# A change to a kernel

A Trainium2 kernel in Tile. Each change is traced through the code before it is run; then its result is given, and at the end why.

## The reference

~~~python
import jax, jax.numpy as jnp
from jax import lax
import numpy as np
D_MODEL = 1024
BATCH = 1
SEQ = 2048
DEPTH = 1
N_MIXERS = 4
EXPAND = 2
EXP_WIDTH = EXPAND * D_MODEL
CHUNK = 128
GM_HEADS = 8
GM_HEAD_DIM = EXP_WIDTH // GM_HEADS
CONV_WIDTH = 31
SHORT_CONV_WIDTH = 3
POOL_WINDOWS = (2, 4, 8, 16)
POOL_GROUP = EXP_WIDTH // len(POOL_WINDOWS)
EPS = 1e-6
N_GM = (DEPTH + 3) // N_MIXERS
N_CV = (DEPTH + 2) // N_MIXERS
N_SC = (DEPTH + 1) // N_MIXERS
N_PL = DEPTH // N_MIXERS
kernel_name = "hybrid_interleaved_conv_pool_gmlp_encoder"
def rmsnorm(x, g):
    xf = x.astype(jnp.float32)
    y = xf * lax.rsqrt(jnp.mean(xf * xf, axis=-1, keepdims=True) + EPS)
    return y.astype(x.dtype) * g
def layernorm(x, g, b):
    xf = x.astype(jnp.float32)
    mu = jnp.mean(xf, axis=-1, keepdims=True)
    xc = xf - mu
    y = xc * lax.rsqrt(jnp.mean(xc * xc, axis=-1, keepdims=True) + EPS)
    return y.astype(x.dtype) * g + b
def depthwise_conv(x, w, pad):
    return lax.conv_general_dilated(
        x, w[:, None, :], window_strides=(1,), padding=[(pad, pad)],
        dimension_numbers=("NWC", "WIO", "NWC"), feature_group_count=x.shape[-1])
def chunked_gmlp(h, w_in, ln_g, ln_b, sp_w, sp_b, w_out):
    bsz, seq, _ = h.shape
    u, v, z = jnp.split(h @ w_in, 3, axis=-1)
    u = jax.nn.gelu(u)
    v = layernorm(jax.nn.gelu(v), ln_g, ln_b)
    v = v.reshape(bsz, seq // CHUNK, CHUNK, GM_HEADS, GM_HEAD_DIM)
    v = jnp.einsum("hpq,bnqhc->bnphc", sp_w, v) + sp_b.T[None, None, :, :, None]
    v = v.reshape(bsz, seq, EXP_WIDTH)
    return (u * v * jax.nn.silu(z)) @ w_out
def conformer_conv(h, w_in, dw_w, dw_b, ln_g, ln_b, w_out):
    a, g, z = jnp.split(h @ w_in, 3, axis=-1)
    y = a * jax.nn.sigmoid(g)
    y = depthwise_conv(y, dw_w, CONV_WIDTH // 2) + dw_b
    y = jax.nn.silu(layernorm(y, ln_g, ln_b))
    return (y * jax.nn.silu(z)) @ w_out
def short_gated_conv(h, w_in, conv_w, w_out):
    bg, cg, v, z = jnp.split(h @ w_in, 4, axis=-1)
    y = bg * depthwise_conv(cg * v, conv_w, SHORT_CONV_WIDTH // 2)
    return (y * jax.nn.silu(z)) @ w_out
def multiscale_pool(h, w_in, pool_w, pool_b, scale, w_out):
    p, z = jnp.split(h @ w_in, 2, axis=-1)
    bsz, seq, _ = p.shape
    pf = p.astype(jnp.float32)
    cs = jnp.concatenate([jnp.zeros((bsz, 1, EXP_WIDTH), jnp.float32),
                          jnp.cumsum(pf, axis=1)], axis=1)
    t = jnp.arange(seq)
    outs = []
    for gi, w in enumerate(POOL_WINDOWS):
        sl = slice(gi * POOL_GROUP, (gi + 1) * POOL_GROUP)
        lo = jnp.clip(t - w // 2, 0, seq - 1)
        hi = jnp.clip(t + w - 1 - w // 2, 0, seq - 1)
        csg = cs[..., sl]
        win_sum = jnp.take(csg, hi + 1, axis=1) - jnp.take(csg, lo, axis=1)
        mean = win_sum / (hi - lo + 1).astype(jnp.float32)[None, :, None]
        d = (mean - pf[..., sl]).astype(p.dtype)
        outs.append(d @ pool_w[gi] + pool_b[gi])
    y = jnp.concatenate(outs, axis=-1) * scale
    return (y * jax.nn.silu(z)) @ w_out
def setup_inputs(seed: int = 0) -> dict:
    key = jax.random.key(seed)
    ks = iter(jax.random.split(key, 40))
    nrm = lambda shape, s: jax.random.normal(next(ks), shape, jnp.float32) * s
    D, E = D_MODEL, EXP_WIDTH
    return {
        "x": nrm((BATCH, SEQ, D), 1.0),
        "c": nrm((BATCH, D), 1.0),
        "norm_g": 1.0 + nrm((DEPTH, D), 0.02),
        "ada_w": nrm((DEPTH, D, 3 * D), 0.5 * D ** -0.5),
        "ada_b": nrm((DEPTH, 3 * D), 0.02),
        "gm_w_in": nrm((N_GM, D, 3 * E), D ** -0.5),
        "gm_ln_g": 1.0 + nrm((N_GM, E), 0.02),
        "gm_ln_b": nrm((N_GM, E), 0.02),
        "gm_sp_w": nrm((N_GM, GM_HEADS, CHUNK, CHUNK), CHUNK ** -0.5),
        "gm_sp_b": 1.0 + nrm((N_GM, GM_HEADS, CHUNK), 0.02),
        "gm_w_out": nrm((N_GM, E, D), E ** -0.5),
        "cv_w_in": nrm((N_CV, D, 3 * E), D ** -0.5),
        "cv_dw_w": nrm((N_CV, CONV_WIDTH, E), CONV_WIDTH ** -0.5),
        "cv_dw_b": nrm((N_CV, E), 0.02),
        "cv_ln_g": 1.0 + nrm((N_CV, E), 0.02),
        "cv_ln_b": nrm((N_CV, E), 0.02),
        "cv_w_out": nrm((N_CV, E, D), E ** -0.5),
        "sc_w_in": nrm((N_SC, D, 4 * E), D ** -0.5),
        "sc_conv_w": nrm((N_SC, SHORT_CONV_WIDTH, E), SHORT_CONV_WIDTH ** -0.5),
        "sc_w_out": nrm((N_SC, E, D), E ** -0.5),
        "pl_w_in": nrm((N_PL, D, 2 * E), D ** -0.5),
        "pl_w": nrm((N_PL, len(POOL_WINDOWS), POOL_GROUP, POOL_GROUP), POOL_GROUP ** -0.5),
        "pl_b": nrm((N_PL, len(POOL_WINDOWS), POOL_GROUP), 0.02),
        "pl_scale": 1.0 + nrm((N_PL, E), 0.1),
        "pl_w_out": nrm((N_PL, E, D), E ** -0.5),
        "final_g": 1.0 + nrm((D,), 0.02),
    }
def reference(x, c, norm_g, ada_w, ada_b,
              gm_w_in, gm_ln_g, gm_ln_b, gm_sp_w, gm_sp_b, gm_w_out,
              cv_w_in, cv_dw_w, cv_dw_b, cv_ln_g, cv_ln_b, cv_w_out,
              sc_w_in, sc_conv_w, sc_w_out,
              pl_w_in, pl_w, pl_b, pl_scale, pl_w_out,
              final_g):
    c_act = jax.nn.silu(c)
    for i in range(DEPTH):
        kind, j = i % N_MIXERS, i // N_MIXERS
        mod = c_act @ ada_w[i] + ada_b[i]
        shift, scale, gate = jnp.split(mod, 3, axis=-1)
        h = rmsnorm(x, norm_g[i]) * (1.0 + scale[:, None, :]) + shift[:, None, :]
        if kind == 0:
            y = chunked_gmlp(h, gm_w_in[j], gm_ln_g[j], gm_ln_b[j],
                             gm_sp_w[j], gm_sp_b[j], gm_w_out[j])
        elif kind == 1:
            y = conformer_conv(h, cv_w_in[j], cv_dw_w[j], cv_dw_b[j],
                               cv_ln_g[j], cv_ln_b[j], cv_w_out[j])
        elif kind == 2:
            y = short_gated_conv(h, sc_w_in[j], sc_conv_w[j], sc_w_out[j])
        else:
            y = multiscale_pool(h, pl_w_in[j], pl_w[j], pl_b[j], pl_scale[j], pl_w_out[j])
        x = x + gate[:, None, :] * y
    return rmsnorm(x, final_g)
_first_inputs = setup_inputs
def setup_inputs(seed=0):
    import zlib
    import numpy as np
    out = dict(_first_inputs(seed))
    spreads = {}
    factors = {'norm_g': 8.0,
     'ada_b': 3.457,
     'gm_ln_g': 8.0,
     'gm_ln_b': 8.0,
     'gm_sp_b': 8.0,
     'final_g': 2.807}
    for name, (base, spread) in spreads.items():
        noise = np.random.default_rng([zlib.crc32(name.encode()), seed]).standard_normal(out[name].shape)
        drawn = base * np.exp(spread * noise) if base else spread * noise
        out[name] = __import__('jax').numpy.asarray(drawn.astype(out[name].dtype))
    for name, factor in factors.items():
        out[name] = (out[name] * factor).astype(out[name].dtype)
    return out
_narrow_inputs = setup_inputs
def setup_inputs(seed=0):
    out = dict(_narrow_inputs(seed))
    wider = {'gm_ln_g': 4.5, 'gm_ln_b': 4.44, 'gm_sp_b': 4.64, 'final_g': 3.28}
    for name, times in wider.items():
        mean = out[name].mean()
        out[name] = (mean + times * (out[name] - mean)).astype(out[name].dtype)
    return out
_drawn_inputs = setup_inputs
def setup_inputs(seed=0):
    import zlib
    import numpy as np
    out = dict(_drawn_inputs(seed))
    spreads = {}
    factors = {}
    for name, (base, spread) in spreads.items():
        noise = np.random.default_rng([zlib.crc32(name.encode()), seed]).standard_normal(out[name].shape)
        drawn = base * np.exp(spread * noise) if base else spread * noise
        out[name] = __import__('jax').numpy.asarray(drawn.astype(out[name].dtype))
    for name, factor in factors.items():
        out[name] = (out[name] * factor).astype(out[name].dtype)
    return out
~~~

## The kernel

This version passes the check below.

~~~python
from contextlib import ExitStack
import concourse.bass as bass
import concourse.tile as tile
from concourse import mybir
from concourse.masks import make_identity
from concourse._compat import with_exitstack
F32 = mybir.dt.float32
F32R = mybir.dt.float32r
BF16 = mybir.dt.bfloat16
AF = mybir.ActivationFunctionType
ALU = mybir.AluOpType
PSUM = bass.MemoryType.PSUM
DRAM = bass.MemoryType.DRAM
P = 128
EPS = 1e-6
@with_exitstack
def kernel_body(
    ctx: ExitStack,
    tc: tile.TileContext,
    x: bass.AP,
    c: bass.AP,
    norm_g: bass.AP,
    ada_w: bass.AP,
    ada_b: bass.AP,
    w_in: bass.AP,
    ln_g: bass.AP,
    ln_b: bass.AP,
    sp_w: bass.AP,
    sp_b: bass.AP,
    w_out: bass.AP,
    final_g: bass.AP,
    out: bass.AP,
):
    nc = tc.nc
    T, D = x.shape
    E = w_out.shape[0]
    H = sp_w.shape[0]
    NB = 2
    TB = T // NB
    HT = TB // 2
    NCH = TB // P
    KD = D // P
    KH = KD // 2
    KE = E // P
    FU = E // H
    FB = 512
    NDB = D // FB
    const = ctx.enter_context(tc.tile_pool(name="const", bufs=1))
    spool = ctx.enter_context(tc.tile_pool(name="spool", bufs=1))
    wraw = ctx.enter_context(tc.tile_pool(name="wraw", bufs=2))
    whp = ctx.enter_context(tc.tile_pool(name="whp", bufs=4))
    wlp = ctx.enter_context(tc.tile_pool(name="wlp", bufs=4))
    cp = ctx.enter_context(tc.tile_pool(name="cp", bufs=15))
    small = ctx.enter_context(tc.tile_pool(name="small", bufs=2))
    acc = ctx.enter_context(tc.tile_pool(name="acc", bufs=6, space=PSUM))
    aux = ctx.enter_context(tc.tile_pool(name="aux", bufs=2, space=PSUM))
    dram = ctx.enter_context(tc.tile_pool(name="dram", bufs=1, space=DRAM))
    def acc_bank(name):
        return acc.tile([P, 512], F32, tag="acc", name=name)
    def aux_bank(name):
        return aux.tile([P, 512], F32, tag="aux", name=name)
    v_dram = [dram.tile([P, NCH, FU], F32, name=f"v_dram{j}") for j in range(H)]
    g_dram = [[dram.tile([P, TB], F32, name=f"g_dram{b}_{e}") for e in range(KE)] for b in range(NB)]
    h_dram = [dram.tile([P, TB], F32, name=f"h_dram{k}") for k in range(KD)]
    gate_dram = dram.tile([1, D], F32, name="gate_dram")
    addt_dram = dram.tile([P, KE, P], F32, name="addt_dram")
    ident = const.tile([P, P], F32, name="ident")
    make_identity(nc, ident)
    ones = const.tile([P, P], F32, name="ones")
    nc.vector.memset(ones, 1.0)
    mhalf = const.tile([P, NCH], F32, name="mhalf")
    nc.vector.memset(mhalf, -0.5)
    mscale = const.tile([P, KD], F32, name="mscale")
    mshift = const.tile([P, KD], F32, name="mshift")
    c_act = const.tile([P, KD], F32, name="c_act")
    lncols = const.tile([P, 2 * KE], F32, name="lncols")
    R_LG, R_LB = 0, KE
    spT = const.tile([P, H, P], F32, name="spT")
    wq = {
        "v": w_in[:, E:2 * E].rearrange("(k p) f -> p k f", p=P),
        "u": w_in[:, 0:E].rearrange("(k p) f -> p k f", p=P),
        "z": w_in[:, 2 * E:3 * E].rearrange("(k p) f -> p k f", p=P),
    }
    ada_v = ada_w.rearrange("(k p) n -> p k n", p=P)
    def rstd_of(ss, n, name):
        r = small.tile([P, n], F32, tag="rstd", name=name)
        m = small.tile([P, n], F32, tag="rstd_in", name=name + "_m")
        nc.vector.tensor_scalar(m, ss, 1.0 / D, EPS, op0=ALU.mult, op1=ALU.add)
        nc.gpsimd.tensor_tensor(r, m, mhalf[:, :n], op=ALU.pow)
        return r
    def normalize_x(xt, name, on_act=False):
        sq = c_tile(f"sq_{name}", (P, D), BF16)
        ss = small.tile([P, 1], F32, tag="ss", name=f"ss_{name}")
        nc.scalar.activation(sq, xt, AF.Square, accum_out=ss)
        r = rstd_of(ss, 1, f"r_{name}")
        if on_act:
            nc.scalar.activation(xt, xt, AF.Copy, scale=r)
        else:
            nc.vector.tensor_scalar(xt, xt, r, None, op0=ALU.mult)
    def split(hi, lo, src):
        nc.scalar.activation(hi, src, AF.Copy)
        nc.vector.tensor_tensor(lo, src, hi.bitcast(F32), op=ALU.subtract)
    def split_w(src, name, shape=(P, KH, P)):
        hi = whp.tile(list(shape), F32R, tag="hi", name=f"hi_{name}")
        lo = wlp.tile(list(shape), F32R, tag="lo", name=f"lo_{name}")
        split(hi, lo, src)
        return hi, lo
    def mm3(ps, sh, sl, mh, ml, first, last):
        nc.tensor.matmul(ps, lhsT=sh, rhs=mh, start=first, stop=False)
        nc.tensor.matmul(ps, lhsT=sh, rhs=ml, start=False, stop=False)
        nc.tensor.matmul(ps, lhsT=sl, rhs=mh, start=False, stop=last)
    def c_tile(name, shape=(P, HT), dt=F32):
        return cp.tile(list(shape), dt, tag="c", name=name)
    A11, A12, A22, S1, S2, S3, S4 = range(7)
    S = [[None] * KH for _ in range(7)]
    def s_slot(i, k, part, dt, name, shape=(P, HT)):
        return spool.tile(list(shape), dt, tag=f"s{part}{i}_{k}", name=name)
    def put(b, i, k, src):
        hi = s_slot(i, k, "h", F32R, f"sh_{b}_{i}_{k}")
        lo = s_slot(i, k, "l", F32R, f"sl_{b}_{i}_{k}")
        split(hi, lo, src)
        S[i][k] = (hi, lo)
    def comb(b, i, k, p, q, op, t=None):
        if t is None:
            t = c_tile(f"st_{b}_{i}_{k}")
        nc.vector.tensor_tensor(t, p, q, op=op)
        put(b, i, k, t)
        return t
    R_C, R_G, R_SH, R_SC, NR = 0, KD, 2 * KD, 3 * KD, 4 * KD
    NF = 6
    def mod_load(pool, j):
        if j % 3 == 2:
            aw = pool.tile([P, 2, KD, P], F32, tag="aw", name=f"aw_{j}")
        else:
            aw = wraw.tile([P, 2, KD, P], F32, tag="raw", name=f"aw_{j}")
        for s in range(2):
            nc.sync.dma_start(aw[:, s], ada_v[:, :, s * D + j * P:s * D + (j + 1) * P])
        return aw
    def mod_sum(j, aw):
        am = s_slot(A22, j % KH, "hl"[j // KH], F32, f"am_{j}", (P, 2, 2, P))
        for k in range(KD):
            a, ck = am[:, k % 2], c_act[:, k:k + 1]
            if k < 2:
                nc.scalar.activation(a, aw[:, :, k, :], AF.Copy, scale=ck)
            else:
                nc.vector.scalar_tensor_tensor(a, aw[:, :, k, :], ck, a, op0=ALU.mult, op1=ALU.add)
            if k == 3:
                yield None
        nc.vector.tensor_tensor(am[:, 0], am[:, 0], am[:, 1], op=ALU.add)
        pm = aux_bank(f"pm_{j}")
        for s in (1, 0):
            nc.tensor.matmul(
                pm[:, s:s + 1], lhsT=am[:, 0, s, :], rhs=ones[:, 0:1], start=True, stop=True
            )
        yield pm
    def mod_cols(cols, j, pm):
        nc.vector.tensor_tensor(
            mscale[:, j:j + 1], pm[:, 1:2], cols[:, R_SC + j:R_SC + j + 1], op=ALU.add
        )
        nc.vector.tensor_scalar(
            mscale[:, j:j + 1], mscale[:, j:j + 1], 1.0, cols[:, R_G + j:R_G + j + 1],
            op0=ALU.add, op1=ALU.mult,
        )
        nc.vector.tensor_tensor(
            mshift[:, j:j + 1], pm[:, 0:1], cols[:, R_SH + j:R_SH + j + 1], op=ALU.add
        )
    def modulate(out, src, k):
        nc.scalar.activation(
            out, src, AF.Identity, bias=mshift[:, k:k + 1], scale=mscale[:, k:k + 1]
        )
    def load_half(pool, m):
        tiles = []
        for ch in range(HT // P):
            xt = pool.tile([P, D], F32, tag="x", name=f"x_{m}_{ch}", bufs=4)
            t0 = m * HT + ch * P
            nc.sync.dma_start(xt, x[t0:t0 + P, :])
            tiles.append(xt)
        return tiles
    def transpose_half(tiles, m, k, bank):
        ps = bank(f"psx_{m}_{k}")
        for ch, xt in enumerate(tiles):
            nc.tensor.transpose(ps[:, ch * P:(ch + 1) * P], xt[:, k * P:(k + 1) * P], ident)
        return ps
    def first_load(k):
        src = w_in[k * P:(k + 1) * P, E:E + NF * FU].rearrange("p (j f) -> p j f", f=FU)
        pieces = []
        for i, (j0, j1) in enumerate(((0, 4), (4, NF))):
            raw = s_slot(S1 if k < KH else S2, k % KH, "hl"[i], F32, f"wf_{k}_{i}", (P, j1 - j0, P))
            nc.sync.dma_start(raw, src[:, j0:j1, 0:P])
            pieces.append(raw)
        return pieces
    def first_split(k, pieces):
        ws = []
        for i, raw in enumerate(pieces):
            n = raw.shape[1]
            hi = whp.tile([P, n, P], F32R, tag="hi", name=f"hi_wf_{k}_{i}")
            lo = wlp.tile([P, n, P], F32R, tag="lo", name=f"lo_wf_{k}_{i}")
            nc.scalar.activation(hi, raw, AF.Copy)
            nc.vector.tensor_tensor(lo, raw, hi.bitcast(F32), op=ALU.subtract)
            ws += [(hi[:, j, :], lo[:, j, :]) for j in range(n)]
        return ws
    class Unit:
        def __init__(self, b, kind, j):
            self.b, self.kind, self.j = b, kind, j
            self.name = f"{b}_{kind}_{j}"
            self.c1 = self.c11 = self.c12 = self.u2 = self.raw = None
            self.eng = nc.gpsimd if kind == "v" else nc.vector
            self.func = AF.Silu if kind == "z" else AF.Gelu_apprx_tanh
        def load(self):
            raw = wraw.tile([P, KD, FU], F32, tag="raw", name=f"raw_{self.name}")
            nc.sync.dma_start(raw, wq[self.kind][:, :, self.j * FU:(self.j + 1) * FU])
            self.raw = raw
            self.b11, self.b12 = raw[:, 0:KH, 0:P], raw[:, 0:KH, P:FU]
            self.b21, self.b22 = raw[:, KH:KD, 0:P], raw[:, KH:KD, P:FU]
        def prod(self, i, w, name):
            hi, lo = w
            ps = acc_bank(f"{name}_{self.name}")
            for k in range(KH):
                mm3(ps, hi[:, k, :], lo[:, k, :], *S[i][k], k == 0, k == KH - 1)
            return ps
        def tile(self, name):
            return c_tile(f"{name}_{self.name}")
        def finish(self, t):
            nc.scalar.activation(t, t, self.func)
        def add(self, ps, t, out=None):
            nc.vector.tensor_tensor(t if out is None else out, ps, t, op=ALU.add)
        def p1(self, ps=None):
            if ps is None:
                w = split_w(self.b11, f"b11_{self.name}")
                ps = self.prod(A11, w, "p1")
            self.c1 = self.tile("c1")
            nc.scalar.activation(self.c1, ps, AF.Copy)
        def t1(self):
            self.eng.tensor_tensor(self.b11, self.b12, self.b11, op=ALU.subtract)
        def p5(self):
            n = self.name
            w = split_w(self.b11, f"t1_{n}")
            nc.vector.tensor_tensor(self.b11, self.b22, self.b11, op=ALU.subtract)
            self.ps5 = self.prod(S1, w, "p5")
        def p6(self):
            n = self.name
            w = split_w(self.b11, f"t2_{n}")
            nc.vector.tensor_tensor(self.b11, self.b21, self.b11, op=ALU.subtract)
            self.eng.tensor_tensor(self.b12, self.b22, self.b12, op=ALU.subtract)
            ps = self.prod(S2, w, "p6")
            if self.c11 is None:
                self.u2 = self.tile("u2")
            else:
                self.u2 = self.c1
            self.u4 = self.tile("u4")
            self.add(ps, self.c1, self.u2)
            self.add(self.ps5, self.u2, self.u4)
        def p3(self):
            w = split_w(self.b22, f"b22_{self.name}")
            ps = self.prod(S4, w, "p3")
            self.c12 = self.tile("c12")
            self.add(ps, self.u4, self.c12)
            self.finish(self.c12)
        def p7(self):
            w = split_w(self.b12, f"t3_{self.name}")
            ps = self.prod(S3, w, "p7")
            self.c22 = self.tile("c22") if self.c12 is None else self.u4
            self.add(ps, self.u4, self.c22)
            self.finish(self.c22)
            self.add(ps, self.u2)
        def p4(self):
            w = split_w(self.b11, f"t4_{self.name}")
            ps = self.prod(A22, w, "p4")
            self.add(ps, self.u2)
            self.finish(self.u2)
        def p2(self, ps=None, tile=None):
            if ps is None:
                w = split_w(self.b21, f"b21_{self.name}")
                ps = self.prod(A12, w, "p2")
            if tile is not None:
                self.c11 = tile
            else:
                self.c11 = self.tile("c11") if self.u2 is None else self.c1
            self.add(ps, self.c1, self.c11)
            self.finish(self.c11)
        def parts(self):
            return {(0, 0): self.c11, (0, 1): self.c12, (1, 0): self.u2, (1, 1): self.c22}
    def after_v(u, m, f, ct, stats):
        n = f"{u.name}_{m}_{f}"
        ps = aux_bank(f"psv_{n}")
        for i in range(HT // P):
            nc.tensor.transpose(ps[:, i * P:(i + 1) * P], ct[:, i * P:(i + 1) * P], ident)
        vt = c_tile(f"vt_{n}", (P, HT // P, P))
        nc.scalar.activation(vt, ps.rearrange("p (i f) -> p i f", f=P), AF.Copy)
        c0 = m * (HT // P)
        for i in range(HT // P):
            nc.vector.bn_stats(stats[:, c0 + i, 2 * u.j + f, :], vt[:, i, :])
        nc.sync.dma_start(
            v_dram[u.j][:, c0:c0 + HT // P, f * P:(f + 1) * P], vt
        )
    def load_v(b, j, mv, lr):
        vt = vp.tile([P, NCH, FU], F32, tag="v", name=f"vn_{b}_{j}")
        nc.sync.dma_start(vt, v_dram[j])
        for ch in range(NCH):
            nc.vector.tensor_scalar(
                vt[:, ch, :], vt[:, ch, :], mv[:, ch, 0:1], lr[:, ch:ch + 1],
                op0=ALU.subtract, op1=ALU.mult,
            )
        at = vp.tile([P, 2, P], F32, tag="at", name=f"at_{b}_{j}")
        nc.sync.dma_start(at, addt_dram[:, 2 * j:2 * j + 2, :])
        return vt, at
    def after_u(u, m, f, vt, at):
        cb = 2 * u.j + f
        n = f"{u.name}_{m}_{f}"
        pm = aux_bank(f"pmix_{n}")
        for i in range(NCH // 2):
            nc.tensor.matmul(
                pm[:, i * P:(i + 1) * P],
                lhsT=vt[:, m * (NCH // 2) + i, f * P:(f + 1) * P], rhs=spT[:, u.j, :],
                start=True, stop=True,
            )
        t = c_tile(f"t_{n}", (P, NCH // 2, P))
        nc.vector.scalar_tensor_tensor(
            t, pm.rearrange("p (n t) -> p n t", t=P), lncols[:, R_LG + cb:R_LG + cb + 1],
            at[:, f:f + 1, :].broadcast_to([P, NCH // 2, P]), op0=ALU.mult, op1=ALU.add,
        )
        ct = u.parts()[m, f]
        nc.vector.tensor_tensor(ct, ct, t.rearrange("p n t -> p (n t)"), op=ALU.mult)
    def after_z(u, uu, m, f):
        ct = u.parts()[m, f]
        nc.vector.tensor_tensor(ct, uu.parts()[m, f], ct, op=ALU.mult)
        nc.sync.dma_start(g_dram[u.b][2 * u.j + f][:, m * HT:(m + 1) * HT], ct)
    def prepare_ln():
        lrows = c_tile("lrows", (P, P))
        nc.sync.dma_start(lrows[0:KE, :], ln_g.rearrange("o (k p) -> (o k) p", p=P))
        nc.sync.dma_start(lrows[KE:2 * KE, :], ln_b.rearrange("o (k p) -> (o k) p", p=P))
        ps = aux_bank("ps_lrows")
        nc.tensor.transpose(ps[:, :2 * KE], lrows[:2 * KE, :], ident[:2 * KE, :2 * KE])
        nc.vector.tensor_copy(lncols, ps[:, :2 * KE])
    def prepare_spatial(g):
        sp_sb = c_tile(f"sp_sb_{g}", (P, 4, P))
        nc.sync.dma_start(sp_sb, sp_w[4 * g:4 * g + 4].rearrange("h p q -> p h q"))
        spb = c_tile(f"spb_{g}", (P, 4, P))
        nc.sync.dma_start(
            spb,
            sp_b[4 * g:4 * g + 4].rearrange("(o h) p -> o h p", o=1).broadcast_to([P, 4, P]),
        )
        ps = aux_bank(f"ps_sp_{g}")
        for i in range(4):
            nc.tensor.transpose(ps[:, i * P:(i + 1) * P], sp_sb[:, i, :], ident)
        nc.vector.tensor_copy(
            spT[:, 4 * g:4 * g + 4, :], ps.rearrange("p (h q) -> p h q", q=P)
        )
        ps = aux_bank(f"ps_rs_{g}")
        nc.tensor.matmul(ps, lhsT=ones, rhs=spT[:, 4 * g:4 * g + 4, :], start=True, stop=True)
        at = vp.tile([P, 4, 2, P], F32, tag="v", name=f"addt_{g}")
        for i in range(4):
            for f in range(2):
                cb = (4 * g + i) * 2 + f
                nc.vector.scalar_tensor_tensor(
                    at[:, i, f, :], ps[:, i * P:(i + 1) * P],
                    lncols[:, R_LB + cb:R_LB + cb + 1], spb[:, i, :],
                    op0=ALU.mult, op1=ALU.add,
                )
        nc.sync.dma_start(
            addt_dram[:, 8 * g:8 * g + 8, :], at.rearrange("p h f q -> p (h f) q")
        )
    def prepare_gate(n, gate_sum):
        k, db = divmod(n, NDB)
        sl = slice(db * FB, (db + 1) * FB)
        gw = c_tile(f"gw_{n}", (P, FB))
        nc.sync.dma_start(gw, ada_v[:, k, 2 * D + db * FB:2 * D + (db + 1) * FB])
        ck = c_act[:, k:k + 1]
        if k == 0:
            nc.vector.tensor_scalar(gate_sum[:, sl], gw, ck, None, op0=ALU.mult)
        else:
            nc.vector.scalar_tensor_tensor(
                gate_sum[:, sl], gw, ck, gate_sum[:, sl], op0=ALU.mult, op1=ALU.add
            )
    def finish_gate(gate_sum):
        for b in range(NDB):
            ps = aux_bank(f"ps_gate_{b}")
            sl = slice(b * FB, (b + 1) * FB)
            grow = c_tile(f"grow_{b}")
            nc.sync.dma_start(grow[0:1, :], ada_b[:, 2 * D + b * FB:2 * D + (b + 1) * FB])
            nc.tensor.matmul(ps, lhsT=ones, rhs=gate_sum[:, sl], start=True, stop=True)
            nc.vector.tensor_tensor(grow[0:1, :], ps[0:1, :], grow[0:1, :], op=ALU.add)
            nc.sync.dma_start(gate_dram[:, sl], grow[0:1, :])
    def prepare_h(tp):
        xt = vp.tile([P, 2, D], F32, tag="v", name=f"x_1_{tp}")
        t0 = TB + tp * 2 * P
        nc.sync.dma_start(xt, x[t0:t0 + 2 * P, :].rearrange("(i p) d -> p i d", p=P))
        for i in range(2):
            normalize_x(xt[:, i, :], f"1_{tp}_{i}", True)
        for k2 in range(KD // 2):
            ps = aux_bank(f"psh_{tp}_{k2}")
            ht = c_tile(f"ht_{tp}_{k2}", (P, 2, 2 * P))
            for kk in range(2):
                k = 2 * k2 + kk
                for i in range(2):
                    nc.tensor.transpose(
                        ps[:, (2 * kk + i) * P:(2 * kk + i + 1) * P],
                        xt[:, i, k * P:(k + 1) * P], ident,
                    )
            for kk in range(2):
                k = 2 * k2 + kk
                modulate(ht[:, kk, :], ps[:, 2 * kk * P:2 * (kk + 1) * P], k)
                nc.sync.dma_start(h_dram[k][:, tp * 2 * P:(tp + 1) * 2 * P], ht[:, kk, :])
    NT = 6
    def out_load(b, n):
        q, e = divmod(n, KE)
        if e % 2 == 0:
            pair = wraw.tile([P, 2, D], F32, tag="raw", name=f"wr_{b}_{n}")
            nc.sync.dma_start(
                pair, w_out[e * P:(e + 2) * P, :].rearrange("(i p) d -> p i d", p=P)
            )
            out_pairs[0] = pair
        gr = c_tile(f"gr_{b}_{n}")
        nc.sync.dma_start(gr, g_dram[b][e][:, q * HT:(q + 1) * HT])
        return out_pairs[0][:, e % 2, :], gr
    out_pairs = [None]
    def out_split(b, n, raw, held=None):
        wr, gr = raw
        name = f"{b}_{n}"
        if held is None:
            gh, gl = c_tile(f"gh_{name}", dt=F32R), c_tile(f"gl_{name}", dt=F32R)
            split(gh, gl, gr)
            ws = [
                split_w(wr[:, db * FB:(db + 1) * FB], f"o{db}_{name}", (P, FB))
                for db in range(NDB)
            ]
            return gh, gl, ws
        t = []
        for m in range(held * 6, held * 6 + 6):
            t.append(s_slot(m // 8, m % 8 // 2, "hl"[m % 2], F32R, f"held_{m}"))
        split(t[0], t[1], gr)
        ws = [(t[2], t[3]), (t[4], t[5])]
        for db in range(NDB):
            split(*ws[db], wr[:, db * FB:(db + 1) * FB])
        return t[0], t[1], ws
    stats = const.tile([P, NCH, KE, 6], F32, name="stats")
    mv = const.tile([P, NCH, 2], F32, name="mv")
    lm = const.tile([P, NCH], F32, name="lm")
    lr = const.tile([P, NCH], F32, name="lr")
    def layer_norm():
        for ch in range(NCH):
            nc.vector.bn_aggr(mv[:, ch, :], stats[:, ch])
        nc.vector.tensor_scalar(lm, mv[:, :, 1], EPS, None, op0=ALU.add)
        nc.gpsimd.tensor_tensor(lr, lm, mhalf, op=ALU.pow)
    gate_sum = None
    for b in range(NB):
        order = range(H) if b else [*range(NF, H), *range(NF)]
        units = [Unit(b, "v", j) for j in order]
        for j in range(H):
            units += [Unit(b, "u", j), Unit(b, "z", j)]
        done = set()
        def after_c11(u):
            after_v(u, 0, 0, u.c11, stats)
            done.add((u.j, 0, 0))
        if b == 0:
            with tc.tile_pool(name="start", bufs=1) as st:
                rows = st.tile([P, P], F32, name="rows")
                nc.sync.dma_start(rows[R_C:R_C + KD, :], c.rearrange("o (k p) -> (o k) p", p=P))
                nc.sync.dma_start(
                    rows[R_G:R_G + KD, :], norm_g.rearrange("o (k p) -> (o k) p", p=P)
                )
                nc.sync.dma_start(
                    rows[R_SH:R_SH + 2 * KD, :],
                    ada_b[:, 0:2 * D].rearrange("o (k p) -> (o k) p", p=P),
                )
                cols = st.tile([P, NR], F32, name="cols")
                ps_r = aux_bank("ps_rows")
                nc.tensor.transpose(ps_r[:, :NR], rows[:NR, :], ident[:NR, :NR])
                nc.scalar.activation(c_act, ps_r[:, R_C:R_C + KD], AF.Silu)
                nc.vector.tensor_copy(cols, ps_r[:, :NR])
                aws, wf, pm = {0: mod_load(st, 0)}, {}, {}
                xh = load_half(st, 0)
                for k in (0, 1, 2):
                    if k:
                        aws[k] = mod_load(st, k)
                    wf[k] = first_load(k)
                a1, first, firsts = [], [], units[H - NF:H]
                def take_a1(k):
                    ps = transpose_half(xh, 0, k, acc_bank if k < 5 else aux_bank)
                    t = s_slot(S4, k % KH, "hl"[k // KH], F32, f"a1_{k}")
                    if k == 0:
                        modulate(t, ps, k)
                    elif k in (1, 3):
                        nc.vector.tensor_copy(t, ps)
                    else:
                        nc.scalar.activation(t, ps, AF.Copy)
                    a1.append(t)
                with tc.manual_schedule(engines={mybir.EngineType.DVE}):
                    _, pm[0] = mod_sum(0, aws[0])
                    for ch, xt in enumerate(xh):
                        normalize_x(xt, f"0_{ch}")
                    mod_cols(cols, 0, pm[0])
                    for k in range(KD):
                        take_a1(k)
                    ws = first_split(0, wf[0])
                    _, pm[1] = mod_sum(1, aws[1])
                    for k in range(KD):
                        if k + 3 < KD:
                            aws[k + 3] = mod_load(st, k + 3)
                            wf[k + 3] = first_load(k + 3)
                        if k == 2:
                            x2 = load_half(st, 1)
                        if k == 4:
                            for u in units[:H - NF]:
                                u.load()
                        if k + 2 < KD:
                            sums = mod_sum(k + 2, aws[k + 2])
                            if k < 4:
                                next(sums)
                        if k + 1 < KD:
                            mod_cols(cols, k + 1, pm[k + 1])
                        if k:
                            modulate(a1[k], a1[k], k)
                        i = A11 if k < KH else A12
                        put(0, i, k % KH, a1[k])
                        if k + 2 < KD:
                            *_, pm[k + 2] = sums
                        for j in range(NF):
                            if k % KH == 0:
                                if k:
                                    firsts[j].p1(first[j])
                                    first[j] = acc_bank(f"p2_{j}")
                                else:
                                    first.append(acc_bank(f"p1_{j}"))
                            mm3(
                                first[j], *ws[j], *S[i][k % KH],
                                k % KH == 0, k % KH == KH - 1,
                            )
                        if k + 1 < KD:
                            ws = first_split(k + 1, wf[k + 1])
                for ch, xt in enumerate(x2):
                    normalize_x(xt, f"0_{4 + ch}", True)
                u6, u7 = units[:2]
                a2 = {}
                tmp4 = st.tile([P, KH, HT], F32, tag="aw", name="st_0")
                tmp = [tmp4[:, k] for k in range(KH)]
                def take_a2(k):
                    for kk in (k, k + KH):
                        ps = transpose_half(x2, 1, kk, aux_bank)
                        a2[kk] = s_slot(S3, k, "hl"[kk // KH], F32, f"a2_{kk}")
                        modulate(a2[kk], ps, kk)
                def sum1(k):
                    comb(0, S1, k, a2[k], a2[k + KH], ALU.add, tmp[k])
                def c11_of(j, tile=None):
                    firsts[j].p2(first[j], tile)
                take_a2(0)
                c11_of(0)
                u6.p1()
                u6.t1()
                take_a2(1)
                sum1(0)
                c11_of(1)
                u6.p2()
                take_a2(2)
                sum1(1)
                c11s = st.tile([P, 2, HT], F32, tag="x", name="c11s_0", bufs=4)
                take_a2(3)
                sum1(2)
                c11_of(2, c11s[:, 0])
                u7.p1()
                u7.t1()
                sum1(3)
                c11_of(3, c11s[:, 1])
                u7.p2()
                u6.p5()
                for k in range(KH):
                    comb(0, S2, k, tmp[k], a1[k], ALU.subtract, tmp[k])
                after_c11(firsts[0])
                after_c11(firsts[1])
                u7.p5()
                u6.p6()
                c11s = st.tile([P, 2, HT], F32, tag="x", name="c11s_1", bufs=4)
                c11_of(4, c11s[:, 0])
                c11_of(5, c11s[:, 1])
                for k in range(KH):
                    comb(0, S3, k, a1[k], a2[k], ALU.subtract)
                u6.p7()
                for k in range(KH):
                    put(0, A22, k, a2[k + KH])
                u6.p4()
                for k in range(KH):
                    comb(0, S4, k, a1[k + KH], tmp[k], ALU.subtract, tmp[k])
                u6.p3()
                for j in range(2, NF):
                    after_c11(firsts[j])
        scope = ExitStack()
        vp = scope.enter_context(tc.tile_pool(name=f"vp{b}", bufs=2))
        heads = {}
        def side(i):
            nonlocal gate_sum
            if i == 0:
                prepare_ln()
            elif i < 3:
                prepare_spatial(i - 1)
            elif i < 7:
                prepare_h(i - 3)
            if i == 3:
                gate_sum = vp.tile([P, D], F32, name="gate_sum", bufs=1)
            if 0 <= i - 4 < KD * NDB:
                prepare_gate(i - 4, gate_sum)
            if i - 4 == KD * NDB:
                finish_gate(gate_sum)
        def after(i):
            u = units[i]
            for n, (m, f) in enumerate(((0, 1), (1, 1), (1, 0), (0, 0))):
                if u.kind == "v":
                    if (u.j, m, f) not in done:
                        after_v(u, m, f, u.parts()[m, f], stats)
                elif u.kind == "u":
                    after_u(u, m, f, *heads[u.j])
                else:
                    after_z(u, units[i - 1], m, f)
                if n < 3:
                    yield
            if b == 0 and i < len(units) - 1:
                side(i)
            if i == H - 1:
                layer_norm()
                heads[0] = load_v(b, 0, mv, lr)
            elif u.kind == "u":
                heads.pop(u.j)
                if u.j + 1 < H:
                    heads[u.j + 1] = load_v(b, u.j + 1, mv, lr)
            yield
        def project(i, u):
            rest = after(i - 1) if i else iter(())
            if u.raw is None:
                u.load()
                if u.c1 is None:
                    u.p1()
                u.t1()
            if b or i > 1:
                u.p5()
            if b or i > 0:
                u.p6()
                next(rest, None)
                u.p3()
                next(rest, None)
                if i == len(units) - 1:
                    for _ in rest:
                        pass
                u.p7()
                next(rest, None)
                u.p4()
                next(rest, None)
        for i, u in enumerate(units):
            project(i, u)
            if i == len(units) - 1:
                scope.close()
                oscope = ExitStack()
                op = oscope.enter_context(tc.tile_pool(name=f"out{b}", bufs=1))
                gate = op.tile([P, D], F32, name=f"gate_{b}")
                nc.sync.dma_start(gate, gate_dram.broadcast_to([P, D]))
                fg = op.tile([P, D], F32, name=f"fg_{b}")
                nc.sync.dma_start(
                    fg, final_g.rearrange("(o d) -> o d", o=1).broadcast_to([P, D])
                )
                loads = {n: out_load(b, n) for n in range(2)}
                preps = {0: out_split(b, 0, loads.pop(0))}
            if u.c11 is None:
                u.p2()
        for _ in after(len(units) - 1):
            pass
        last = b == NB - 1
        pending, po, pt = [], {}, {}
        NM = 2 * KE - (NT if last else 0)
        banks = [(ch, db) for ch in range(HT // P) for db in range(NDB)]
        def out_mm(q, e, ch, db):
            gh, gl, ws = preps[q * KE + e]
            cs = slice(ch * P, (ch + 1) * P)
            mm3(po[ch, db], gh[:, cs], gl[:, cs], *ws[db], e == 0, e == KE - 1)
        def gated(q, ch, db):
            t = c_tile(f"yt_{b}_{q}_{ch}_{db}")
            nc.vector.tensor_tensor(
                t, po[ch, db], gate[:, db * FB:(db + 1) * FB], op=ALU.mult
            )
            return t
        def load_y(q, ch):
            y = op.tile([P, D], F32, tag="y", name=f"y_{b}_{q}_{ch}", bufs=2)
            t0 = b * TB + q * HT + ch * P
            nc.sync.dma_start(y, x[t0:t0 + P, :])
            return y, out[t0:t0 + P, :]
        def finish(q, ch, pt, y=None):
            y, dst = y or load_y(q, ch)
            for db in range(NDB):
                sl = slice(db * FB, (db + 1) * FB)
                nc.vector.tensor_tensor(y[:, sl], y[:, sl], pt[ch, db], op=ALU.add)
            sq = c_tile(f"sqy_{b}_{q}_{ch}", (P, D), BF16)
            ss = small.tile([P, 1], F32, tag="ss", name=f"ssy_{b}_{q}_{ch}")
            nc.scalar.activation(sq, y, AF.Square, accum_out=ss)
            r = rstd_of(ss, 1, f"ry_{b}_{q}_{ch}")
            nc.vector.scalar_tensor_tensor(y, y, r, fg, op0=ALU.mult, op1=ALU.mult)
            nc.sync.dma_start(dst, y)
        for n in range(NM):
            q, e = divmod(n, KE)
            if n + 2 < 2 * KE:
                loads[n + 2] = out_load(b, n + 2)
            if n + 1 < NM:
                preps[n + 1] = out_split(b, n + 1, loads.pop(n + 1))
            for ch, db in banks:
                if e == 0:
                    name = f"po_{b}_{q}_{ch}_{db}"
                    po[ch, db] = (aux_bank if (ch, db) in banks[6:] else acc_bank)(name)
                out_mm(q, e, ch, db)
            if pending and e % 2 == 1:
                finish(*pending.pop(0))
            if not last and e % 8 == 3:
                k = 2 * q + e // 8
                at = op.tile([P, 2, 2, HT], F32, name=f"a_{k}", tag="a")
                for i in range(2):
                    nc.sync.dma_start(
                        at[:, i].rearrange("p m t -> p (m t)"), h_dram[k + i * KH]
                    )
                a11, a21, a12, a22 = at[:, 0, 0], at[:, 0, 1], at[:, 1, 0], at[:, 1, 1]
                put(1, A11, k, a11)
                s1 = comb(1, S1, k, a21, a22, ALU.add)
                s2 = comb(1, S2, k, s1, a11, ALU.subtract)
                comb(1, S4, k, a12, s2, ALU.subtract)
                put(1, A12, k, a12)
                comb(1, S3, k, a11, a21, ALU.subtract)
                put(1, A22, k, a22)
            if e == KE - 3:
                ys = [load_y(q, ch) for ch in range(2)] + [None, None]
            if e == KE - 1:
                pt = {bk: gated(q, *bk) for bk in banks}
                pending = [(q, ch, pt, ys[ch]) for ch in range(HT // P)]
        if not last:
            for args in pending:
                finish(*args)
        else:
            for n in range(NM, 2 * KE):
                if n + 2 < 2 * KE:
                    loads[n + 2] = out_load(b, n + 2)
                preps[n] = out_split(b, n, loads.pop(n), n - NM)
            for ch in range(HT // P):
                y, dst = load_y(1, ch)
                ss = small.tile([P, NDB], F32, tag="ss2", name=f"ss2_{ch}")
                for db in range(NDB):
                    sl = slice(db * FB, (db + 1) * FB)
                    for e in range(KE - NT, KE):
                        out_mm(1, e, ch, db)
                    nc.vector.tensor_tensor(y[:, sl], y[:, sl], gated(1, ch, db), op=ALU.add)
                    sq = c_tile(f"sqy_{b}_1_{ch}_{db}", (P, FB), BF16)
                    nc.scalar.activation(sq, y[:, sl], AF.Square, accum_out=ss[:, db:db + 1])
                st1 = small.tile([P, 1], F32, tag="ss", name=f"st1_{ch}")
                nc.vector.tensor_tensor(st1, ss[:, 0:1], ss[:, 1:2], op=ALU.add)
                r = rstd_of(st1, 1, f"ry_{b}_1_{ch}")
                for db in range(NDB):
                    sl = slice(db * FB, (db + 1) * FB)
                    nc.vector.scalar_tensor_tensor(
                        y[:, sl], y[:, sl], r, fg[:, sl], op0=ALU.mult, op1=ALU.mult
                    )
                    nc.sync.dma_start(dst[:, sl], y[:, sl])
        oscope.close()
_INS = [
    "x", "c", "norm_g", "ada_w", "ada_b", "gm_w_in", "gm_ln_g", "gm_ln_b",
    "gm_sp_w", "gm_sp_b", "gm_w_out", "final_g",
]
def kernel(**inputs):
    import numpy as _np
    import concourse.bacc as _bacc
    import concourse.tile as _tile
    from concourse import mybir as _mybir
    from concourse.bass_utils import run_bass_kernel_spmd as _run
    nc = _bacc.Bacc("TRN2", target_bir_lowering=False, num_devices=1)
    arrays, args = {}, []
    for name in _INS:
        a = _np.asarray(inputs[name])
        if name in ("x", "ada_w", "gm_w_in", "gm_sp_w", "gm_sp_b", "gm_w_out"):
            a = a.reshape(a.shape[1:])
        a = _np.ascontiguousarray(a)
        arrays[f"in_{name}_dram"] = a
        args.append(
            nc.dram_tensor(
                f"in_{name}_dram", a.shape, _mybir.dt.from_np(a.dtype), kind="ExternalInput"
            ).ap()
        )
    shape = arrays["in_x_dram"].shape
    args.append(
        nc.dram_tensor("out_dram", shape, _mybir.dt.float32, kind="ExternalOutput").ap()
    )
    with _tile.TileContext(nc) as tc:
        kernel_body(tc, *args)
    r = _run(nc, [arrays], core_ids=[0])
    return r.results[0]["out_dram"].reshape((1, *shape))
~~~

## The check

Each version is built for the chip and then run in the instruction-level simulator with its race detector on. The run must end, and the outputs must be finite and agree with the reference within bounds. A version can fail by a data race, a semaphore race, a deadlock, NaN or inf, wrong values, a read of memory that it has not written, or a refusal by the build. The simulator fills memory that was never written with NaN and refuses most reads of bytes that still belong to an earlier tile. Tile gives a tile its slot at its first write; tiles of one tag take their slots in the order in which the code first writes them, while other ready work may be reordered; a deadlock over slots is found when the kernel is built.

## Change 1, to the kernel above

~~~diff
--- before.py
+++ after.py
@@ -1,4 +1,5 @@
 from contextlib import ExitStack
+from functools import partial
 import concourse.bass as bass
 import concourse.tile as tile
 from concourse import mybir
@@ -442,7 +443,8 @@
             nc.vector.bn_aggr(mv[:, ch, :], stats[:, ch])
         nc.vector.tensor_scalar(lm, mv[:, :, 1], EPS, None, op0=ALU.add)
         nc.gpsimd.tensor_tensor(lr, lm, mhalf, op=ALU.pow)
-    gate_sum = None
+    gate_sum = vp = None
+    carry = []
     for b in range(NB):
         order = range(H) if b else [*range(NF, H), *range(NF)]
         units = [Unit(b, "v", j) for j in order]
@@ -584,7 +586,11 @@
                 for j in range(2, NF):
                     after_c11(firsts[j])
         scope = ExitStack()
-        vp = scope.enter_context(tc.tile_pool(name=f"vp{b}", bufs=2))
+        def open_vp():
+            nonlocal vp
+            vp = scope.enter_context(tc.tile_pool(name=f"vp{b}", bufs=2))
+        if not carry:
+            open_vp()
         heads = {}
         def side(i):
             nonlocal gate_sum
@@ -633,6 +639,10 @@
                 u.p5()
             if b or i > 0:
                 u.p6()
+                while carry:
+                    carry.pop(0)()
+                    if not carry:
+                        open_vp()
                 next(rest, None)
                 u.p3()
                 next(rest, None)
@@ -675,12 +685,12 @@
                 t, po[ch, db], gate[:, db * FB:(db + 1) * FB], op=ALU.mult
             )
             return t
-        def load_y(q, ch):
+        def load_y(q, ch, b=b, op=op):
             y = op.tile([P, D], F32, tag="y", name=f"y_{b}_{q}_{ch}", bufs=2)
             t0 = b * TB + q * HT + ch * P
             nc.sync.dma_start(y, x[t0:t0 + P, :])
             return y, out[t0:t0 + P, :]
-        def finish(q, ch, pt, y=None):
+        def finish(q, ch, pt, y=None, b=b, fg=fg, load_y=load_y):
             y, dst = y or load_y(q, ch)
             for db in range(NDB):
                 sl = slice(db * FB, (db + 1) * FB)
@@ -725,8 +735,9 @@
                 pt = {bk: gated(q, *bk) for bk in banks}
                 pending = [(q, ch, pt, ys[ch]) for ch in range(HT // P)]
         if not last:
-            for args in pending:
+            for args in pending[:2]:
                 finish(*args)
+            carry = [partial(finish, *args) for args in pending[2:]] + [oscope.close]
         else:
             for n in range(NM, 2 * KE):
                 if n + 2 < 2 * KE:
@@ -751,7 +762,7 @@
                         y[:, sl], y[:, sl], r, fg[:, sl], op0=ALU.mult, op1=ALU.mult
                     )
                     nc.sync.dma_start(dst[:, sl], y[:, sl])
-        oscope.close()
+            oscope.close()
 _INS = [
     "x", "c", "norm_g", "ada_w", "ada_b", "gm_w_in", "gm_ln_g", "gm_ln_b",
     "gm_sp_w", "gm_sp_b", "gm_w_out", "final_g",
~~~

### Trace

1. The hunks, in order.
- Import of `partial`; no buffers.
- `vp = None` and `carry = []` before the `b` loop; `vp` is now rebound by a helper.
- `open_vp()` opens pool `vp{b}` (tags "v", "at", `gate_sum`) at once only when `carry` is empty.
- In `project`, after `u.p6()`: the entries of `carry` run, then `open_vp()`. Touches tag "c" (15 slots of `cp`), tag "y" (2 slots of `out0`), "ss", "rstd", and `out`.
- `load_y` binds `b` and `op` as defaults; `finish` binds `b`, `fg`, `load_y`.
- For b = 0: `finish` runs for `pending[:2]`; `pending[2:]` and `oscope.close` go to `carry`.
- `oscope.close()` at the end moves into the `else` branch (b = 1 only).

2. Do the deferred calls see block 0's names? `partial(finish, *args)` holds b = 0's `finish` and (1, 2, pt, None), (1, 3, pt, None). `y or load_y(q, ch)` uses the bound `load_y`: t0 = 0·1024 + 512 + 256 = 768 and 896, the right rows of `x` and `out`. `fg` is `fg_0`, loaded in block 0, in a pool still open. `oscope.close` is the bound method of block 0's stack. `c_tile`, `small` and `rstd_of` do not depend on `b`. The bindings are right.

3. Is `vp` used before it is opened? With b = 0 `carry` is empty and `vp0` opens as before. With b = 1, `project(0)` has `rest = iter(())`; `load`, `p1`, `t1`, `p5`, `p6` use `wraw`, `whp`, `wlp`, `acc`, `cp` only. The loop then pops finish(2), finish(3), close, and opens `vp1`. The first use is `load_v` in `after(7)`; `side` is guarded by `b == 0`. The stale `vp0` is never touched.

4. Pool nesting and space. `out0` opens after `scope.close()` and closes before `vp1` opens; no pool opens in between. `vp1` and `out0` never coexist, and no pool grows. The `nonlocal vp` binds the variable of `kernel_body`, the one `load_v` reads.

5. Tag "y", 2 slots. Order for q = 1: `ys` loads y(1,0), y(1,1) at n = 29; finish(0), finish(1) read and store them. y(1,2) is written in the deferred finish(2) and takes the slot of y(1,0), whose readers come earlier in the code. y(1,3) follows y(1,1) likewise. No cycle on this tag by itself.

6. Tag "c", 15 slots: how many are live across the new gap? At n = 31, `pt = {bk: gated(q, *bk) for bk in banks}` writes 8 `yt` tiles, (ch, db) for ch 0..3. `gh`, `gl` of prep 31 are freed after the last matmul, `gr` of load 31 after its split. The four finishes of q = 0 were popped at n = 17, 19, 21, 23. The temporaries of `comb(1, ...)` at n = 3, 11, 19, 27 are read by `put` or the next `comb` and are free again. All unit tiles of block 0: those of `v` were read by `after_v`, those of `u` by `after_z`, those of `z` by the stores to `g_dram`.
- finish(0): 8 yt; the two adds free yt(0,0), yt(0,1); `sq` takes one and is freed after its write. Peak at most 9.
- finish(1): the same; 4 yt remain, (2,0), (2,1), (3,0), (3,1).
- Unit 1_v_0: `p1` writes `c1` (5); `p5` takes none; `p6` with `self.c11 is None` writes `u2` and `u4` (7).
- finish(2): `sq` of shape (P, 1024) bf16, 2 KiB, as the slot; at most 8, then 5 once yt(2,·) are read.
- finish(3): at most 6, then 3.
- `p3` c12, `p7` reuses `u4` (`self.c12 is None` is false), `p2` reuses `c1`: 4.
The peak is 8 or 9 of 15. Since a slot comes from the free pool at the first write, `c1`, `u2`, `u4` do not have to wait for the held yt tiles. If slots went strictly in rotation, `c1`, `u2`, `u4` are the 11th to 13th tiles after the first yt (8 yt, 2 sq, then three), so they would land on slots of tiles before yt(0,0): still free. The two deferred `sq` are the 14th and 15th. `c12` is the 16th, on yt(0,0)'s slot, long read. Both readings close without a deadlock.

7. PSUM. `gated` reads all eight `po` banks at n = 31, unchanged, so the six "acc" and two "aux" banks are free for `p1`, `p5`, `p6` of block 1. `finish` touches no PSUM. `ps5` is read by `self.add(self.ps5, self.u2, self.u4)` inside `p6`, ahead of the deferred work, so no accumulation group spans the inserted calls in a new way.

8. Tags "ss", "rstd", "rstd_in", 2 slots each. Each `finish` writes and consumes its own `ss`, `m`, `r`; the unit's products use none. The order finish(0..3) is kept, so slot reuse waits only on earlier readers.

9. Other tags across the gap. "raw": the last pair of `out_load` (n = 30) is read by splits 30 and 31, and raw_1_v_0 comes after that in the code, as before. The S operands for block 1 are written by `put(1, ...)` for k = 2q + e//8 = 0..3 at n = 3, 11, 19, 27, before `p1`. Tag "a" in `out0` is finished by then.

10. Neighbours on each engine. VectorE: the adds of `p6`, then the adds into `y`, `tensor_scalar` for `m`, the final `scalar_tensor_tensor`, then the split of `p3`. ScalarE: `Square` between `Copy` splits. GpSimd: `pow` after the `b12` subtraction of `p6`, on other tiles. Every operand starts at partition 0 and no instruction changes form. The deferred work depends on nothing from unit 1_v_0, and that unit on nothing from it, apart from slots counted in step 6.

11. Does `vp1` reuse bytes of `out0` while the stores of y(1,2), y(1,3) are in flight? The close is traced after both `nc.sync.dma_start(dst, y)` lines, and `open_vp()` after the close, so both stores are among the accessors of their tiles when the pool is released. The first write to `vp1` comes eight units later in any case, correcting for the count: in `after(7)`, during `project(8)`. Rows 768–1023 of `out` are each written once.

12. The last block. `carry` is empty after `project(0)`, so the `while` is skipped for i ≥ 1 and `vp1` opens once. `scope.close()` at i = 23 closes it, `out1` opens, and the `else` branch closes it. For b = 0 the `while` sees an empty list throughout.

13. Weighing. No fault was found in bindings, slot counts, PSUM use or pool order. The riskiest new accesses are the late reads of `pt[2, db]`, `pt[3, db]` and `fg_0` during block 1; they are closed by `+ [oscope.close]` standing last in `carry` and by the peak of 9 against `bufs=15`. The version should build and give the same values as before.

Verdict before the run: it passes the check (chance of passing: 88 in 100).

### Result

The version passed the check.

## Why change 1 passed

A near version produced NaN or inf:

~~~text
output 0 (1, 2048, 1024): relative error nan (under 2e-2 is asked for); farthest at (0, 768, 0): nan for 1.7896668910980225; 262144 of 2097152 elements are not finite
~~~

From that version to this one:

~~~diff
--- before.py
+++ after.py
@@ -686,10 +686,10 @@
             )
             return t
-        def load_y(q, ch):
+        def load_y(q, ch, b=b, op=op):
             y = op.tile([P, D], F32, tag="y", name=f"y_{b}_{q}_{ch}", bufs=2)
             t0 = b * TB + q * HT + ch * P
             nc.sync.dma_start(y, x[t0:t0 + P, :])
             return y, out[t0:t0 + P, :]
-        def finish(q, ch, pt, y=None):
+        def finish(q, ch, pt, y=None, b=b, fg=fg, load_y=load_y):
             y, dst = y or load_y(q, ch)
             for db in range(NDB):
~~~

The change held because the deferred `finish` calls keep block 0's `b`. `carry` is filled at the end of block 0 but runs inside `project(0)` of block 1, when the loop variable `b` is already 1. The rule comes from the code: a nested function reads `b` when it is called, while a default argument is fixed at the `def`.

With `def load_y(q, ch, b=b, op=op)`, the line `t0 = b * TB + q * HT + ch * P` gives 768 and 896 for (q, ch) = (1, 2) and (1, 3).

The near version has `def load_y(q, ch)`, so `t0` becomes 1792 and 1920. The two deferred stores go to block 1's last rows, and no instruction writes rows 768–1023 of `out`. That is 256 × 1024 = 262144 elements starting at row 768, which matches "farthest at (0, 768, 0): nan" and "262144 of 2097152 elements are not finite". The NaN is the simulator's fill for unwritten memory.

By the code, `op`, `fg` and `load_y` still name block 0's objects when `carry` runs, since they are rebound only at or after the last unit. In `finish`, `b` feeds only tile names. So `b=b` in `load_y` is the deciding binding; removing the bindings singly was not run.

On a chip. No chip run of this version is shown, and a pass in the simulator leaves that open.

The trace in hindsight. Step 2 decided it: it checked the bindings and computed t0 = 768 and 896, exactly the rows lost in the near version.

Step 3 is false in "use `wraw`, `whp`, `wlp`, `acc`, `cp` only": `prod` also reads the `S[i][k]` tiles of `spool`. Its conclusion about `vp` stands.

Step 13 ranked the late reads of `pt` and `fg_0` as riskiest; the near run points instead to `b` in `load_y`. Step 11 assumed how a closed pool's bytes are released, and step 6 argued two slot policies. Slots are assigned when the kernel is built, where a deadlock over slots is found; the build went through and the simulator run reported no fault on either point.

To carry over. When a change defers a nested helper into the next trip of a Python loop, check every enclosing variable it reads at the moment it is called, and compute the DRAM rows it then addresses.
